# A change to a kernel

A Trainium2 kernel in raw Bass. Each change is traced through the code before it is run; then its result is given, and at the end why.

## The inputs

From the reference program:

~~~python
D_MODEL = 1024
BATCH = 1
SEQ = 1024
DEPTH = 1
DEC_BATCH = 8
DEC_SEQ = 1
PAST_LEN = 1024
PAGE_SIZE = 128
DIL_GROUPS = ((128, 1), (512, 4), (2048, 16))
N_GROUPS = len(DIL_GROUPS)
HEADS_PER_GROUP = 4
ATT_HEADS = N_GROUPS * HEADS_PER_GROUP
ATT_HEAD_DIM = 64
ATT_WIDTH = ATT_HEADS * ATT_HEAD_DIM
ATT_OUT_WIDTH = HEADS_PER_GROUP * ATT_HEAD_DIM
ALIBI_EXP = 8.0
DN_HEADS = 4
DN_HEAD_DIM = 128
DN_WIDTH = DN_HEADS * DN_HEAD_DIM
DN_CONV = 4
DN_CHUNK = 64
DT_MIN = 1e-3
DT_MAX = 1e-1
D_FF = 2816
FFN_CONV = 3
DEEPNORM_ALPHA = (2 * DEPTH) ** 0.25
DEEPNORM_BETA = (8 * DEPTH) ** -0.25
LN_EPS = 1e-5
RMS_EPS = 1e-6
OFF_DN_QKV = 3 * ATT_WIDTH
OFF_DN_Z = OFF_DN_QKV + 3 * DN_WIDTH
OFF_DN_BETA = OFF_DN_Z + DN_WIDTH
OFF_DN_A = OFF_DN_BETA + DN_HEADS
OFF_GATE = OFF_DN_A + DN_HEADS
IN_WIDTH = OFF_GATE + 2 * D_MODEL
kernel_name = 'hybrid_dilated_attn_gated_deltanet_convffn_deepnorm_step'
~~~

The reference program's inputs, by name, type and shape:

~~~text
x_prompt: float32 [1, 1024, 1024]
x_sample: float32 [8, 1, 1024]
cache_kv_w128: float32 [1, 8, 128, 2, 4, 64]
cache_kv_w512: float32 [1, 8, 512, 2, 4, 64]
cache_kv_w2048: float32 [1, 8, 1024, 2, 4, 64]
state_dn_conv: float32 [1, 8, 3, 1536]
state_dn_S: float32 [1, 8, 4, 128, 128]
state_ffn_conv: float32 [1, 8, 2, 2816]
w_in: float32 [1, 1024, 6408]
w_dn_conv: float32 [1, 4, 1536]
dn_a_log: float32 [1, 4]
dn_dt_bias: float32 [1, 4]
dn_onorm_w: float32 [1, 128]
w_att_out: float32 [1, 256, 1024]
w_dn_out: float32 [1, 512, 1024]
w_o: float32 [1, 1024, 1024]
ln1_g: float32 [1, 1024]
ln1_b: float32 [1, 1024]
w_up: float32 [1, 1024, 5632]
w_ffn_conv: float32 [1, 3, 2816]
b_ffn_conv: float32 [1, 2816]
w_down: float32 [1, 2816, 1024]
ln2_g: float32 [1, 1024]
ln2_b: float32 [1, 1024]
~~~

## The kernel

This version passes the check below. Parts that the changes do not touch are left out, as marked.

~~~python
import numpy as np
import concourse.bass as bass
from concourse import mybir
from contextlib import ExitStack
F32 = mybir.dt.float32
F32R = mybir.dt.float32r
ALU = mybir.AluOpType
ACT = mybir.ActivationFunctionType
AX = mybir.AxisListType
P = 128
D_MODEL, SEQ, SAMPLES = 1024, 1024, 8
D_FF = 2816
DIL = ((128, 1), (512, 4), (2048, 16))
GROUPS, HPG, HD = 3, 4, 64
ATT_W = GROUPS * HPG * HD
DN_H, DN_D = 4, 128
TOK = SEQ + SAMPLES
THIRDS = 3
TW = TOK // THIRDS
# ... lines 20 to 27 left out
NEG = -1e30
# ... lines 29 to 34 left out
BLOCKS = 8
TILES = SEQ // P
# ... lines 37 to 59 left out
HB = P // 2
QB = HB // 2
# ... lines 62 to 64 left out
def build(nc, I, O):
    ctx = ExitStack()
    with ctx:
        def sem(name):
            return ctx.enter_context(nc.semaphore(name))
        def held(stack, name, shape, dt=F32):
            return stack.enter_context(nc.sbuf_tensor(name, shape, dt))
        att_scr = nc.dram_tensor("att_scr", [GROUPS, SEQ, HPG * 66], F32).ap()
# ... lines 73 to 78 stand in the diff
        wh = held(ctx, "wh", [P, 2, KT * P], F32R)
        wl = held(ctx, "wl", [P, 2, KT * P], F32R)
        cst = held(ctx, "cst", [P, C_END])
        ident = cst[:, C_ID:C_ID + P]
# ... lines 83 to 86 left out
        with early:
# ... lines 88 to 91 left out
            bias = held(early, "bias", [P, 4, 2, P])
# ... lines 93 to 98 left out
            pre = held(early, "pre", [P, 2, 3 + TOK])
            cb = held(early, "cb", [P, TOK])
            thb = held(early, "thb", [P, TOK])
# ... lines 102 to 109 left out
        with middle:
# ... lines 111 to 128 left out
            with ExitStack() as zone:
                Ew = held(zone, "Ew", [P, 4, P])
                sqk, sqq = (held(zone, n, [P, 4, P]) for n in ("sqk", "sqq"))
                kd, vp = (held(zone, n, [P, 2, 4, P]) for n in ("kd", "vp"))
            held(middle, "room", [P, 4 * TOK - 4 * P])
            gth = held(middle, "gth", [P, 2, TOK])
            dqk = held(middle, "dqk", [P, 2, 8, P])
            dv = held(middle, "dv", [P, 4, P])
            zin = held(middle, "zin", [P, 4, P])
            rn = held(middle, "rn", [P, 12, DN_H])
            dcst = held(middle, "dcst", [P, D_END])
            cf = held(middle, "cf", [P, 5, DN_H * TILES])
            onh = held(middle, "onh", [P, 1])
            part = ExitStack()
            with part:
# ... lines 144 to 146 left out
                of = held(part, "of", [P, 4, P])
                ATm = held(part, "ATm", [P, 2, 4 * P])
                us, XT, S = (held(part, n, [P, 4 * P]) for n in ("us", "XT", "S"))
                Xw, Loff, Yw = (held(part, n, [P, 4, HB]) for n in ("Xw", "Loff", "Yw"))
# ... lines 151 to 156 stand in the diff
            with part:
                sS = held(part, "sS", [P, DN_H, SAMPLES, P])
                sin = held(part, "sin", [P, 16, SAMPLES])
                s64 = held(part, "s64", [P, 6, 64])
# ... lines 161 to 178 left out
        with ExitStack() as part:
            dwh = held(part, "dwh", [P, KT - 1, PIECES[-1] * P], F32R)
            dwl = held(part, "dwl", [P, KT - 1, PIECES[-1] * P], F32R)
            dws = held(part, "dws", [P, KT - 3, PIECES[-1] * P])
        U = ctx.enter_context(nc.psum_tensor("U", [P, 3, 512], F32))
        B34 = ctx.enter_context(nc.psum_tensor("B34", [P, 2, 512], F32))
# ... lines 185 to 191 stand in the diff
        w_hi, w_lo = sem("w_hi"), sem("w_lo")
        slice_done = sem("slice_done")
# ... lines 194 to 204 left out
        conv_step, conv_tanh, conv_out, conv_stored, tail_stored = (
            sem("conv_step"), sem("conv_tanh"), sem("conv_out"), sem("conv_stored"), sem("tail_stored"))
        small_step = sem("small_step")
        sample_rows = sem("sample_rows")
        samp_in, samp_pe, samp_act, samp_dve = sem("samp_in"), sem("samp_pe"), sem("samp_act"), sem("samp_dve")
        dcst_in, dn_in, z_in, att_in = sem("dcst_in"), sem("dn_in"), sem("z_in"), sem("att_in")
# ... lines 211 to 219 left out
        last_in = [sem(f"last_in{n}") for n in range(3)]
# ... lines 221 to 227 stand in the diff
        g_turned, g_stored, g_in = sem("g_turned"), sem("g_stored"), sem("g_in")
# ... lines 229 to 235 stand in the diff
        ks_done, r_ready, qs_taken, u_done, u_taken, od_done, o_ready, s_ready = (
            sem("ks_done"), sem("r_ready"), sem("qs_taken"), sem("u_done"), sem("u_taken"), sem("od_done"),
            sem("o_ready"), sem("s_ready"))
        o_squared, o_summed, o_rooted, on_ready, on_done, of_ready, of_high, of_low = (
            sem("o_squared"), sem("o_summed"), sem("o_rooted"), sem("on_ready"), sem("on_done"), sem("of_ready"),
# ... lines 241 to 255 left out
        def after(eng, s, n):
            if not (isinstance(n, int) and n <= 0):
                eng.wait_ge(s, n)
# ... lines 259 to 266 left out
            def link(self, ins):
                self.n += 1
                ins.then_inc(self.s, 1)
                self.eng.wait_ge(self.s, self.base + self.n)
# ... lines 271 to 305 left out
        QUARTER = [slice(n * QB, (n + 1) * QB) for n in range(4)]
        def quarter_blocks(which=range(4)):
# ... lines 308 to 311 left out
        LEVELS = 6
        class Beside:
# ... lines 314 to 316 left out
            def run(self, n):
                end = min(self.c + n, QUARTERS * self.units)
                for c in range(self.c, end):
                    x, q = c // QUARTERS, c % QUARTERS
                    if q == 0:
                        self.start_unit(self.u + x, (self.par + x) % 2)
                    self.quarter(self.u + x, (self.par + x) % 2, q // 6, q % 6)
                self.c = end
            def rest(self):
                self.run(QUARTERS * self.units)
        def tiles():
            u = U_GATE + EARLY
# ... lines 329 to 335 stand in the diff
                    yield f, j, 2 * f + j
# ... lines 337 to 378 left out
        def _(sp):
            sp.dma_start(stage[:, 0, :], I["wu"][0]).then_inc(w_in[0], 16)
            for i, (a, b) in enumerate(X_PIECES):
                sp.dma_start(xraw[:, a:b, :], I["xT"][:, a:b, :]).then_inc(x_in[i], 16)
            sp.dma_start(stage[:, 1, :], I["wu"][1]).then_inc(w_in[1], 16)
            def load(u, par):
                sp.wait_ge(w_lo, u - 1)
                sp.dma_start(stage[:, par, :], I["wu"][bass.ds(u, 1)].squeeze(0)).then_inc(w_in[par], 16)
# ... lines 387 to 390 left out
            def next_bias(g):
                sp.wait_ge(biased, g * BLOCKS)
                sp.dma_start(bias[:], I["bias"][g]).then_inc(bias_in, 16)
                if g == 2:
                    sp.wait_ge(taken, ALL_QKV)
                    for grp in range(GROUPS):
                        keep = min(DIL[grp][0], SEQ)
                        sp.dma_start(O[f"kv{grp}"], qkv[:, GT[grp] + 2:GT[grp] + 6, SEQ - keep:TOK]).then_inc(
                            kv_stored, 16)
# ... lines 400 to 405 stand in the diff
                src = I[f"cache{g}"].rearrange("b (c j d) e -> (b c) j d e", c=16, d=DIL[g][1])
                sp.dma_start(dst[:, n], src[:, 4 * t:4 * t + 4, 0, 256 * a:256 * a + 256]).then_inc(sems, 16)
            for b, par, g, n, prev, kind in blocks_of(sp, next_bias):
                load(b + (U_BLK + 2), par)
                if isinstance(b, int) and b in (2 * BLOCKS + 4, 2 * BLOCKS + 5):
                    sp.wait_ge(kv_stored, 48)
                    for m in ((0, 1) if b == 2 * BLOCKS + 4 else (2, 3, 4)):
                        cached(m, keys, samp_in)
# ... lines 414 to 419 stand in the diff
                        sp.wait_ge(sample_rows, 2)
                        sp.dma_start(dn_scr[0:12, :, SEQ:TOK].rearrange("f p b -> p f b"), sacc[:, 1]).then_inc(
# ... lines 422 to 424 left out
                if g == 0:
                    sp.dma_start(att_scr[0][bass.ds(b * P, P), :], src).then_inc(o_stored[par], 16)
                elif g == 1:
                    dst = att_scr[1].rearrange("(i d) c -> d i c", d=4)
                    sp.dma_start(dst[bass.ds(n[0], 1), par * P:(par + 1) * P, :].squeeze(0), src).then_inc(
                        o_stored[par], 16)
                else:
                    dst = att_scr[2].rearrange("(i d) c -> d i c", d=16)
                    for r in range(2):
                        sp.dma_start(dst[bass.ds(n * 2 + r, 1)].squeeze(0), src[64 * r:64 * r + 64, :]).then_inc(
# ... lines 435 to 440 stand in the diff
            sp.wait_ge(pv_done, 24)
            sp.wait_ge(conv_out, 17)
# ... lines 443 to 445 left out
            def gate_out(u, par):
                sp.wait_ge(taken, (u + 1) * 3)
                sp.dma_start(gate_scr[bass.ds(u - U_GATE, 1)].squeeze(0), gth[:, par, :]).then_inc(gate_stored[par], 16)
# ... lines 449 to 464 stand in the diff
            decays(0)
# ... lines 466 to 469 left out
            for i, u, units in tiles():
# ... lines 471 to 476 left out
                if i > 0:
# ... lines 478 to 492 stand in the diff
            def gates_of(f, par):
                sp.dma_start(gates[:, par, :, :], gate_scr[bass.ds(f * 2, 2)].rearrange("g p t -> p g t")).then_inc(
# ... lines 495 to 497 left out
            sp.dma_start(sin[:], dn_scr[:, :, SEQ:TOK].rearrange("f p b -> p f b")).then_inc(ds_in, 16)
            for h in range(DN_H):
                sp.dma_start(sS[:, h], I["sS"][:, h]).then_inc(state_in[h], 16)
# ... lines 501 to 629 left out
        def _(pe):
# ... lines 631 to 743 left out
            for n in range(18):
                dst = (B34, B56, B7)[n // 8]
                dst = dst[0:SAMPLES, n % 8 // 4, n % 4 * P:(n % 4 + 1) * P] if n < 16 else \
# ... lines 747 to 777 left out
            pe.wait_ge(samp_dve, 4)
# ... lines 779 to 790 left out
            pe.wait_ge(samp_dve, 5)
# ... lines 792 to 796 left out
            heads = [(h, slice(h * P, (h + 1) * P)) for h in range(DN_H)]
# ... lines 798 to 809 stand in the diff
                for h, c in heads:
                    nc.tensor.matmul(B34[:, 0, c], dqk[:, t % 2, 4 + h, :], S[:, c], start=True, stop=True)
                for h, c in heads:
                    ins = nc.tensor.matmul(B34[:, 1, c], dqk[:, t % 2, h, :], S[:, c], start=True, stop=True)
                ins.then_inc(ks_done, 1)
            def updates(t):
                pe.wait_ge(r_ready, t + 1)
                pe.wait_ge(xt_ready, (t + 1) * (LEVELS + 1))
                pe.wait_ge(xt_diag, (t + 1) * 2)
                for h, c in heads:
                    ins = nc.tensor.matmul(B34[:, 0, c], XT[:, c], us[:, c], start=True, stop=True)
                ins.then_inc(u_done, 1)
# ... lines 822 to 827 stand in the diff
                    ins = nc.tensor.matmul(B34[:, 0, c], kd[:, t % 2, h, :], us[:, c], start=True, stop=True)
                ins.then_inc(od_done, 1)
# ... lines 830 to 842 stand in the diff
                    state_read(TILES - 1)
                    beside.run(5)
                    updates(TILES - 1)
                    beside.run(3)
                    outputs(TILES - 1)
# ... lines 848 to 861 stand in the diff
                    ins = nc.tensor.matmul(B34[:, 1, c], dqk[:, i % 2, 4 + h, :], dqk[:, i % 2, h, :], start=True,
                                           stop=True)
# ... lines 864 to 870 stand in the diff
                beside.run(f_x)
                for lv in range(LEVELS):
# ... lines 873 to 879 stand in the diff
                        for h, n, r, c in quarter_blocks():
                            ins = nc.tensor.matmul(B56[r, 1, c], Lb[(lv + 1) % 2][r, h, :], X[r, h, :], start=True,
# ... lines 882 to 904 left out
                    if lv not in (1, 5) or i == 0 and lv == 1:
                        beside.run(f_level[lv] + (2 if i == 0 and lv in (1, 3, 4) else 0))
# ... lines 907 to 913 stand in the diff
                        ins.then_inc(z_done, 1)
# ... lines 915 to 1124 left out
        def _(act):
# ... lines 1126 to 1144 left out
            act.dma_start(bias[:], I["bias"][0]).then_inc(bias_in, 16)
# ... lines 1146 to 1152 left out
            nc.scalar.activation(babuf[:, 2], babuf[:, 0], ACT.Tanh, scale=0.5).then_inc(ba_act, 1)
            nc.scalar.activation(babuf[:, 4], babuf[:, 3], ACT.Exp, scale=-1.0).then_inc(ba_act, 1)
# ... lines 1155 to 1158 left out
            for b, par, g, n, prev, kind in blocks_of(act):
# ... lines 1160 to 1162 left out
                def take_part(j):
                    if kind == "att":
                        take(u, j, qkv[:, bass.ds(u, 1), third(j)].squeeze(1))
# ... lines 1166 to 1171 stand in the diff
                after(act, pv_done, b)
                nc.scalar.activation(vtok[:, par, :], B7[:, 0:256], ACT.Copy).then_inc(v_taken, 1)
# ... lines 1174 to 1176 left out
                for slot in range(HPG):
                    h = (slot % 2) * 2 + slot // 2
                    ins = nc.scalar.activation(pb[:, slot, 0:parts, :], sb[:, slot, 0:parts, :], ACT.Exp,
                                               bias=nmax[:, slot:slot + 1], accum_out=obuf[:, par, h, 64:65])
# ... lines 1181 to 1184 left out
                if parts == 2:
                    src, dst = B56[:, :, :], pts[:].rearrange("p (a c) k -> p a (c k)", a=2)
                else:
                    src = B56[:].rearrange("p a (c t k) -> p a c t k", t=2, k=P)[:, :, :, 0, :]
                    dst = pts[:].rearrange("p (a c t) k -> p a c t k", a=2, t=2)[:, :, :, 0, :]
                nc.scalar.activation(dst, src, ACT.Copy).then_inc(pt_taken, 1)
                take_part(2)
                if kind != "att":
                    f = b - BLOCKS
                    after(act, conv_stored, f * 16)
                if kind == "dn":
                    act.wait_ge(conv_step, f * CONV_STEPS + CONV_STEPS)
# ... lines 1197 to 1202 stand in the diff
                        nc.scalar.activation(sacc[:, 1], sacc[:, 0], ACT.Tanh, scale=0.5).then_inc(sample_rows, 1)
            def start_unit(u, par):
                high(u + 1, 1 - par)
            def quarter(u, par, j, c):
                if c == 5:
# ... lines 1208 to 1210 left out
                    nc.scalar.activation(gth[:, par, third(j)], U[:, j, 0:TW], ACT.Tanh, scale=0.5).then_inc(taken, 1)
# ... lines 1212 to 1220 left out
            nc.scalar.activation(sq[:, :, 0, :], sq[:, :, 0, :], ACT.Copy, scale=HD ** -0.5).then_inc(samp_act, 1)
# ... lines 1222 to 1227 left out
            nc.scalar.activation(gT[:], B56[0:DN_H * TILES, 0, 0:P], ACT.Copy).then_inc(g_turned, 1)
# ... lines 1229 to 1232 left out
            nc.scalar.activation(onh[:], cst[:, C_ON:C_ON + 1], ACT.Copy, scale=0.5).then_inc(cf_act, 1)
            beside.run(S_FILLS[2])
            act.wait_ge(samp_pe, 5)
            act.wait_ge(samp_dve, 3)
# ... lines 1237 to 1239 left out
            def decay_of(t):
                act.wait_ge(decay_sum, t + 1)
                for h in range(DN_H):
# ... lines 1243 to 1248 stand in the diff
            beside.run(S_FILLS[4])
# ... lines 1250 to 1255 stand in the diff
                after(act, of_low, t)
                for h in range(DN_H):
                    ins = nc.scalar.activation(of[:, h, :], B34[:, 1, h * P:(h + 1) * P], ACT.Identity, bias=0.0,
                                               scale=cf[:, 1, t * DN_H + h:t * DN_H + h + 1])
                ins.then_inc(qs_taken, 1)
# ... lines 1261 to 1266 stand in the diff
            def out_high(t):
                act.wait_ge(of_ready, t + 1)
                nc.scalar.activation(oh[:, 2:6, t * P:(t + 1) * P], of[:], ACT.Copy).then_inc(of_high, 1)
# ... lines 1270 to 1280 stand in the diff
                    beside.run(5)
                    update_of(TILES - 1)
                    beside.run(3)
                    out_squares(TILES - 1)
# ... lines 1285 to 1294 stand in the diff
                beside.run(f_mask)
                act.wait_ge(x_done, i + 1)
                nc.scalar.activation(X[:], four(B56[:, 0, 0:4 * QB]), ACT.Copy).then_inc(x_taken, 1)
                beside.run(f_x)
                for lv in range(LEVELS):
                    act.wait_ge(y_done, i * LEVELS + (lv + 1))
                    if lv < LEVELS - 1:
                        nc.scalar.activation(Y[:], four(B56[:, 1, 0:4 * QB]), ACT.Copy).then_inc(y_taken, 1)
                    else:
                        nc.scalar.activation(Yw[HI], four(B56[HI, 1, 0:4 * HB]), ACT.Copy).then_inc(y_taken, 1)
                    if lv == LEVELS - 2:
                        act.wait_ge(x_added, i * (LEVELS - 1) + lv)
                        act.wait_ge(xt_ready, i * (LEVELS + 1) + (lv + 1))
# ... lines 1308 to 1320 left out
                    beside.run(f_level[lv] + (2 if i == 0 and lv in (1, 3, 4) else 0))
# ... lines 1322 to 1334 stand in the diff
            nc.scalar.activation(babuf[0:SAMPLES, 6, TILES, :], babuf[0:SAMPLES, 1, TILES, :], ACT.Exp).then_inc(
                ds_act, 1)
            beside.run(3)
            act.wait_ge(ds_in, 16)
            nc.scalar.activation(s64[:, 0, :], sin[:, 0:8, :].rearrange("p h b -> p (h b)"), ACT.Square,
                                 scale=0.5).then_inc(ds_act, 1)
            beside.run(10)
            act.wait_ge(ds_o, 1)
            nc.scalar.activation(s64[:, 0, 0:32], B7[:, 0:32], ACT.Square).then_inc(ds_act, 1)
            beside.rest()
            act.wait_ge(of_ready, TILES + 1)
            nc.scalar.activation(oh[:, 2:6, SEQ:TOK], sof[:], ACT.Copy).then_inc(of_high, 1)
            def merge_high(f):
                for j in range(THIRDS):
                    act.wait_ge(merged, f * 3 + (j + 1))
                    nc.scalar.activation(xh[:, bass.ds(f, 1), third(j)].squeeze(1), cc[:, third(j)], ACT.Copy,
                                         scale=0.5).then_inc(m_high, 1)
# ... lines 1352 to 1354 left out
            def square(f, j, s, count):
                act.wait_ge(used, count)
                dst = power[:, third(j)] if f == 0 else ab[:, s % 3 * TW:(s % 3 + 1) * TW]
                nc.scalar.activation(dst, acc[:, f, third(j)], ACT.Square).then_inc(ln_sq, 1)
            def affine(ln, j, q):
                act.wait_ge(ln_cent, (ln * THIRDS + j) * PAIRS + q + 1)
                for f in (2 * q, 2 * q + 1):
                    g, b = (C_G1, C_B1) if ln == 0 else (C_G2, C_B2)
                    ins = nc.scalar.activation(acc[:, f, third(j)], acc[:, f, third(j)], ACT.Identity,
                                               bias=cst[:, b + f:b + f + 1], scale=cst[:, g + f:g + f + 1])
# ... lines 1365 to 1397 left out
            for n, f0, u0, before in pieces():
                for p, par, i in ffn_tiles(act, f0, n):
# ... lines 1400 to 1410 left out
                    nc.scalar.activation(gl[:], cc[:], ACT.Gelu_apprx_tanh,
                                         bias=cst[:, bass.ds(F + C_FFB, 1)]).then_inc(f_gelu, 1)
# ... lines 1413 to 1439 left out
        def _(dve):
# ... lines 1441 to 1492 left out
            for b, par, g, n, prev, kind in blocks_of(dve):
# ... lines 1494 to 1512 left out
                after(dve, o_taken, b)
                nc.vector.tensor_reduce(nmax[:], sb[:, :, 0:parts, :], AX.XY, ALU.max, negate=True).then_inc(maxed, 1)
# ... lines 1515 to 1520 stand in the diff
                    dnw = [cst[:, bass.ds(f * 4 + (C_DNW + i), 1)] for i in range(4)]
                    dve.wait_ge(conv_out, f + 1)
# ... lines 1523 to 1610 left out
            nc.vector.tensor_tensor(ol[:, 0:2, SEQ:TOK], B34[:, 1, 0:2 * SAMPLES].rearrange("p (n b) -> p n b", n=2),
                                    oh[:, 0:2, SEQ:TOK].bitcast(F32), ALU.subtract).then_inc(ao_low, 1)
# ... lines 1613 to 1617 left out
            dve.wait_ge(dcst_in, 16)
# ... lines 1619 to 1625 stand in the diff
            def coefs(t):
                th = slice(t * DN_H, (t + 1) * DN_H)
                return [cf[:, n, th] for n in range(4)]
            def key_norms(t):
                dve.wait_ge(squared, t * 2 + 1)
                dn.link(nc.vector.tensor_reduce(small(0), sqk[:], AX.X, ALU.add))
                nc.vector.tensor_scalar(small(1), small(0), RMS_EPS, None, ALU.add).then_inc(k_summed, 1)
                dve.wait_ge(k_summed, t + 1)
                dn.link(nc.vector.reciprocal(small(3), small(1)))
# ... lines 1635 to 1669 stand in the diff
                dve.wait_ge(ks_done, t + 1)
                dn.link(nc.vector.tensor_tensor(heads4(S[:]), heads4(S[:]), per_head(coefs(t)[2]), ALU.mult))
            def new_state(t):
# ... lines 1673 to 1675 left out
                nc.vector.tensor_tensor(of[:], of[:], AT4, ALU.add).then_inc(o_ready, 1)
            def out_norms(t):
                dve.wait_ge(o_squared, t + 1)
                dn.link(nc.vector.tensor_reduce(small(8), sqq[:], AX.X, ALU.add))
                nc.vector.scalar_tensor_tensor(small(9), small(8), 1.0 / DN_D, small(6 + t % 2), ALU.mult, ALU.add).then_inc(
                    o_summed, 1)
            def out_scaled(t):
                dve.wait_ge(o_rooted, t + 1)
                nc.vector.tensor_tensor(of[:], of[:], per_head(small(10)), ALU.mult).then_inc(on_ready, 1)
# ... lines 1685 to 1695 stand in the diff
                    out_gated(TILES - 2)
# ... lines 1697 to 1702 left out
                    out_gated(TILES - 1)
                    out_low(TILES - 1)
# ... lines 1705 to 1713 stand in the diff
                        after(dve, y_done, i * LEVELS + lv)
                        dn.link(nc.vector.tensor_tensor(Lb[lv % 2][:], LTq[:], lev(lv + 2), ALU.mult))
                    if lv == 0:
                        late_masks(i)
                    if lv < LEVELS - 1:
                        dve.wait_ge(z_done, i * (LEVELS - 1) + (lv + 1))
                        if lv < LEVELS - 2:
                            nc.vector.tensor_tensor(X[:], X[:], four(B56[:, 0, 0:4 * QB]), ALU.add).then_inc(x_added, 1)
                        else:
                            r = QUARTER[1]
                            nc.vector.tensor_copy(Xw[r, :, 0:QB], four(B56[r, 0, 0:4 * QB])).then_inc(x_added, 1)
                    dve.wait_ge(zt_done, i * LEVELS + (lv + 1))
                    if lv < LEVELS - 2:
                        nc.vector.tensor_tensor(XTq[:], XTq[:], four(B7[:, 0:4 * QB]), ALU.add).then_inc(xt_ready, 1)
                    elif lv == LEVELS - 2:
# ... lines 1729 to 1732 left out
                        ins.then_inc(xt_ready, 1)
# ... lines 1734 to 1766 left out
                    out_norms(i - 1)
# ... lines 1768 to 1773 stand in the diff
            by_b = lambda ap: ap.unsqueeze(1).to_broadcast([SAMPLES, SAMPLES, DN_H])
            eye8 = ident[0:SAMPLES, 0:SAMPLES].unsqueeze(2).to_broadcast([SAMPLES, SAMPLES, DN_H])
# ... lines 1776 to 1791 left out
            def group_of(n):
                h, b0 = n // 2, n % 2 * 4
                col = h * SAMPLES + b0
# ... lines 1795 to 1801 stand in the diff
            for n in range(8):
# ... lines 1803 to 1816 left out
            nc.vector.scalar_tensor_tensor(sof[:], sof[:], onh[:], sin[:, 12:16, :], ALU.mult, ALU.mult).then_inc(
# ... lines 1818 to 1948 left out
def layout(x):
# ... lines 1950 to 1963 left out
        for kind in kinds:
# ... lines 1965 to 2006 left out
    bias = np.full((3, P, 4, 2, P), NEG, f)
# ... lines 2008 to 2045 left out
def gather(r):
    y = r["y"].transpose(2, 1, 0).reshape(TOK, D_MODEL)
    heads = (2, HPG, HD)
# ... lines 2049 to 2054 left out
    dn = r["dnconv"].transpose(2, 1, 0).reshape(3 + SAMPLES, 12 * P)
# ... lines 2056 to 2066 left out
    ins = {name[3:]: nc.dram_tensor(name, a.shape, mybir.dt.from_np(a.dtype), kind="ExternalInput").ap()
           for name, a in arrays.items()}
# ... lines 2069 to 2073 left out
~~~

## The check

Each version is built for the chip and then run in the instruction-level simulator with its race detector on. The run must end, and the outputs must be finite and agree with the reference within bounds. A version can fail by a data race, a semaphore race, a deadlock, NaN or inf, wrong values, a read of memory that it has not written, or a refusal by the build. The simulator fills memory that was never written with NaN and refuses most reads of bytes that still belong to an earlier tile.

## Change 1, to the kernel above

~~~diff
--- before.py
+++ after.py
@@ -73,6 +73,7 @@
         dn_scr = nc.dram_tensor("dn_scr", [16, P, TOK], F32).ap()
         g_scr = nc.dram_tensor("g_scr", [TILES, DN_H * P], F32).ap()
         gate_scr = nc.dram_tensor("gate_scr", [16, P, TOK], F32).ap()
+        tok_scr = nc.dram_tensor("tok_scr", [12, SEQ, P], F32).ap()
         xh = held(ctx, "xh", [P, KT, TOK], F32R)
         xl = held(ctx, "xl", [P, KT, TOK], F32R)
         stage = held(ctx, "stage", [P, 2, KT * P])
@@ -151,6 +152,7 @@
                 LTq, XTq, Lo32, X, Y = (held(part, n, [P, 4, QB]) for n in ("LTq", "XTq", "Lo32", "X", "Y"))
                 Lb = [held(part, f"Lb{n}", [P, 4, QB]) for n in range(2)]
                 gT = held(part, "gT", [DN_H * TILES, P])
+                qkt = held(part, "qkt", [P, 8, P])
                 four = lambda ap: ap.rearrange("p (h k) -> p h k", h=4)
                 XTf = four(XT[:])
             part = ExitStack()
@@ -185,7 +187,8 @@
         B56 = ctx.enter_context(nc.psum_tensor("B56", [P, 2, 512], F32))
         B7 = ctx.enter_context(nc.psum_tensor("B7", [P, 512], F32))
         consts_in, wba_in, wba_split = sem("consts_in"), sem("wba_in"), sem("wba_split")
-        x_in = [sem(f"x_in{i}") for i in range(4)]
+        piece_in = [sem(f"piece_in{i}") for i in range(4)]
+        x_in, state_in = piece_in, piece_in
         x_hi, x_lo = sem("x_hi"), sem("x_lo")
         zeroed = sem("zeroed")
         w_in = [sem("w_in0"), sem("w_in1")]
@@ -221,7 +224,6 @@
         ds_in, ds_pe, ds_act, ds_dve, ds_scaled, ds_prod, ds_new, ds_o = (
             sem(n) for n in ("ds_in", "ds_pe", "ds_act", "ds_dve", "ds_scaled", "ds_prod", "ds_new", "ds_o"))
         half_set = sem("half_set")
-        state_in = [sem(f"state_in{h}") for h in range(DN_H)]
         values_in = sem("values_in")
         ss_ready, rs_ready = sem("ss_ready"), sem("rs_ready")
         cf_pe, cf_dve, cf_act = sem("cf_pe"), sem("cf_dve"), sem("cf_act")
@@ -229,7 +231,9 @@
         decay_sum, decay_exp, decay_weighted = sem("decay_sum"), sem("decay_exp"), sem("decay_weighted")
         front_done = sem("front_done")
         squared, k_summed, k_rooted = sem("squared"), sem("k_summed"), sem("k_rooted")
-        side_ready = sem("side_ready")
+        kd_ready, vp_ready, at_ready = sem("kd_ready"), sem("vp_ready"), sem("at_ready")
+        rows_turned, kq_in, v_in = sem("rows_turned"), sem("kq_in"), sem("v_in")
+        turned_stored = [sem("turned_stored0"), sem("turned_stored1")]
         lb_ready, xt_ready, xt_diag = sem("lb_ready"), sem("xt_ready"), sem("xt_diag")
         x_done, x_taken, y_done, y_taken, z_done, x_added, zt_done = (
             sem("x_done"), sem("x_taken"), sem("y_done"), sem("y_taken"), sem("z_done"), sem("x_added"), sem("zt_done"))
@@ -329,7 +333,7 @@
             for i, n in enumerate(BESIDE_TILE):
                 yield i, u, n
                 u += n
-        FILLS = {1: (0, 2, 4, 1, (2, 0, 2, 0, 0, 2), 2), 2: (2, 4, 6, 2, (2, 1, 2, 1, 1, 3), 4)}
+        FILLS = {1: (0, 0, 4, 1, (2, 0, 2, 0, 0, 2), 2), 2: (0, 0, 8, 2, (2, 1, 2, 1, 1, 3), 4)}
         def mix_slices():
             for f in range(KT):
                 for j in (0, 1):
@@ -400,6 +404,12 @@
             def rows_out(f, n):
                 sp.wait_ge(conv_out, f + 2)
                 sp.dma_start(dn_scr[bass.ds(f, 1), :, 0:n].squeeze(0), thb[:, 0:n]).then_inc(conv_stored, 16)
+            def turned_out(f, par):
+                sp.wait_ge(rows_turned, f + 1)
+                for q in range(4):
+                    dst = tok_scr[bass.ds(f, 1)].squeeze(0).rearrange("(n t) (q e) -> q t n e", t=QB, e=QB)[q]
+                    sp.dma_start(dst, pre[QUARTER[q], par, 3:3 + SEQ].rearrange("t (n e) -> t n e", e=QB)).then_inc(
+                        turned_stored[par], 16)
             def cached(n, dst, sems):
                 g, t = ((0, 0), (0, 1), (2, 0), (1, 0), (1, 1))[n]
                 a = dst is vals
@@ -414,6 +424,8 @@
                 if kind != "att" and not (isinstance(b, int) and b == BLOCKS):
                     first_z = isinstance(b, int) and b == 2 * BLOCKS + 4
                     rows_out(b - (BLOCKS + 1), SEQ if kind == "dn" or first_z else TOK)
+                    if kind == "dn" or first_z:
+                        turned_out(b - (BLOCKS + 1), 1 - par)
                     if isinstance(b, int) and b == 2 * BLOCKS + 5:
                         sp.wait_ge(conv_step, 12 * CONV_STEPS + SAMPLE_STEPS)
                         sp.dma_start(O["dnconv"], tails[:]).then_inc(tail_stored, 16)
@@ -435,6 +447,8 @@
                             o_stored[par], 16)
             rows_out(2 * BLOCKS - 1, TOK)
             sp.wait_ge(conv_stored, 16 * 16)
+            for par in (0, 1):
+                sp.wait_ge(turned_stored[par], 64 * 6)
             sp.wait_ge(tail_stored, 32)
             for par in (0, 1):
                 sp.wait_ge(o_stored[par], 16 * (4 + 4 + 8))
@@ -449,16 +463,19 @@
             def qk_rows(t):
                 sp.dma_start(dqk[:, t % 2], dn_scr[0:8, :, t * P:(t + 1) * P].rearrange("f p t -> p f t")).then_inc(
                     dn_in, 16)
-            def v_rows(t):
-                sp.dma_start(dv[:], dn_scr[8:12, :, t * P:(t + 1) * P].rearrange("f p t -> p f t")).then_inc(dn_in, 16)
+            def kq_turned(t):
+                sp.dma_start(qkt[:], tok_scr[0:8, t * P:(t + 1) * P, :].rearrange("f t e -> t f e")).then_inc(kq_in, 16)
+            def v_turned(t):
+                sp.dma_start(dv[:], tok_scr[8:12, t * P:(t + 1) * P, :].rearrange("f t e -> t f e")).then_inc(v_in, 16)
             def decays(t):
                 sp.dma_start(ET[:].rearrange("p h q -> p (h q)"), g_scr[t:t + 1, :].to_broadcast([P, DN_H * P])).then_inc(
                     g_in, 16)
             load(U_GATE + 2, 0)
             for n in range(SK // 4):
                 cached(n, vals, values_in)
+            kq_turned(0)
             qk_rows(0)
-            v_rows(0)
+            v_turned(0)
             sp.wait_ge(g_turned, 1)
             sp.dma_start(g_scr.rearrange("t (h q) -> (t h) q", h=DN_H), gT[:]).then_inc(g_stored, 16)
             sp.wait_ge(g_stored, 16)
@@ -478,15 +495,18 @@
                     after(sp, of_ready, i - 1)
                     sp.dma_start(zin[:], dn_scr[12:16, :, (i - 1) * P:i * P].rearrange("f p t -> p f t")).then_inc(z_in, 16)
                 if i + 1 < TILES:
-                    sp.wait_ge(front_done, i * 4 + 2)
-                    v_rows(i + 1)
                     sp.wait_ge(decay_weighted, i + 1)
                     decays(i + 1)
                     after(sp, ks_done, i)
                     qk_rows(i + 1)
+                    sp.wait_ge(kd_ready, i + 1)
+                    kq_turned(i + 1)
                 for x in range(1, units):
                     gate_out(u + x - 1, (u + x - 1) % 2)
                     load(u + x + 2, (u + x) % 2)
+                if i + 1 < TILES:
+                    sp.wait_ge(vp_ready, i + 1)
+                    v_turned(i + 1)
                 gate_out(u + units - 1, (u + units - 1) % 2)
             sp.wait_ge(s_ready, TILES + 1)
             sp.dma_start(O["pS"], S[:]).then_inc(state_stored, 16)
@@ -798,12 +818,12 @@
             def turned(t):
                 pe.wait_ge(on_ready, t + 1)
                 for h, c in heads:
-                    ins = nc.tensor.transpose(B34[:, 1, c], of[:, h, :], ident)
+                    ins = nc.tensor.transpose(B7[:, c], of[:, h, :], ident)
                 ins.then_inc(on_done, 1)
             def state_read(t):
                 pe.wait_ge(s_ready, t + 1)
                 if t + 1 < TILES:
-                    pe.wait_ge(side_ready, t * 3 + 6)
+                    pe.wait_ge(at_ready, t + 2)
                 else:
                     pe.wait_ge(ao_low, TILES + 1)
                     pe.wait_ge(of_ready, TILES - 1)
@@ -822,6 +842,7 @@
             def outputs(t):
                 pe.wait_ge(u_taken, t + 1)
                 pe.wait_ge(qs_taken, t + 1)
+                pe.wait_ge(kd_ready, t + 1)
                 for h, c in heads:
                     nc.tensor.matmul(B34[:, 1, c], ATm[:, t % 2, c], us[:, c], start=True, stop=True)
                 for h, c in heads:
@@ -830,13 +851,7 @@
             for i, u, units in tiles():
                 beside = Beside(u, u % 2, units, quarter, start_unit)
                 f_turn, f_keys, f_mask, f_x, f_level, f_scan = FILLS[units]
-                if i < TILES:
-                    pe.wait_ge(dn_in, 32 * i + 32)
-                    after(pe, xt_ready, i * (LEVELS + 1))
-                    for h, c in heads:
-                        ins = nc.tensor.transpose(B7[:, c], dqk[:, i % 2, 4 + h, :], ident)
-                    ins.then_inc(front_done, 1)
-                    beside.run(f_turn)
+                after(pe, xt_ready, i * (LEVELS + 1))
                 if i > 1:
                     turned(i - 2)
                 if i == TILES:
@@ -848,14 +863,9 @@
                     beside.rest()
                     turned(TILES - 1)
                     break
-                for h, c in heads:
-                    ins = nc.tensor.transpose(B56[:, 1, c], dv[:, h, :], ident)
-                ins.then_inc(front_done, 1)
-                for h, c in heads:
-                    ins = nc.tensor.transpose(B56[:, 0, c], dqk[:, i % 2, h, :], ident)
-                ins.then_inc(front_done, 1)
                 beside.run(f_keys)
-                after(pe, of_ready, i - 1)
+                pe.wait_ge(dn_in, 16 * i + 16)
+                after(pe, o_ready, i - 1)
                 pe.wait_ge(ao_low, i + 1)
                 for h, c in heads:
                     nc.tensor.matmul(B34[:, 0, c], dqk[:, i % 2, 4 + h, :], dqk[:, i % 2, 4 + h, :], start=True, stop=True)
@@ -864,7 +874,6 @@
                 ins.then_inc(front_done, 1)
                 beside.run(f_mask)
                 pe.wait_ge(xt_ready, i * (LEVELS + 1) + 1)
-                pe.wait_ge(squared, i * 2 + 2)
                 for h, n, r, c in quarter_blocks():
                     ins = nc.tensor.matmul(B56[r, 0, c], XTq[r, h, :], ident[r, r], start=True, stop=True)
                 ins.then_inc(x_done, 1)
@@ -873,7 +882,6 @@
                     if lv == 0:
                         pe.wait_ge(x_taken, i + 1)
                         pe.wait_ge(lb_ready, i + 1)
-                        pe.wait_ge(side_ready, i * 3 + 1)
                     else:
                         pe.wait_ge(x_added, i * (LEVELS - 1) + lv)
                     if lv < LEVELS - 2:
@@ -907,7 +915,7 @@
                     pe.wait_ge(y_taken, i * LEVELS + (lv + 1))
                     pe.wait_ge(xt_ready, i * (LEVELS + 1) + (lv + 1))
                     if lv == 0:
-                        pe.wait_ge(side_ready, i * 3 + 2)
+                        after(pe, of_ready, i - 1)
                     if lv < LEVELS - 2:
                         for h, n, r, c in quarter_blocks():
                             ins = nc.tensor.matmul(B56[r, 0, c], XTq[r, h, :], Y[r, h, :], start=True, stop=True)
@@ -1166,6 +1174,8 @@
                         return
                     if j == 0:
                         act.wait_ge(conv_out, b - BLOCKS)
+                        if kind == "dn" or isinstance(b, int) and b < 2 * BLOCKS + 6:
+                            after(act, turned_stored[par], (b - (BLOCKS + par)) * 32)
                     take(u, j, pre[:, par, 3 + j * TW:3 + (j + 1) * TW])
                 take_part(0)
                 act.wait_ge(v_done, b + 1)
@@ -1197,6 +1207,7 @@
                     nc.scalar.activation(thb[:, 0:SEQ], cb[:, 0:SEQ], ACT.Tanh, scale=0.5).then_inc(conv_tanh, 1)
                 elif kind == "z":
                     act.wait_ge(taken, u * 3 + 3)
+                    act.wait_ge(rows_turned, 12)
                     nc.scalar.activation(thb[:], pre[:, par, 3:3 + TOK], ACT.Tanh, scale=0.5).then_inc(conv_tanh, 1)
                     if isinstance(b, int) and b == 2 * BLOCKS + 4:
                         act.wait_ge(conv_step, 12 * CONV_STEPS + SAMPLE_STEPS)
@@ -1243,6 +1254,10 @@
                     ins = nc.scalar.activation(ET[:, h, :], ET[:, h, :], ACT.Exp,
                                                bias=cf[:, 4, t * DN_H + h:t * DN_H + h + 1])
                 ins.then_inc(decay_exp, 1)
+            def squares(t):
+                act.wait_ge(kq_in, 16 * t + 16)
+                nc.scalar.activation(sqk[:], qkt[:, 4:8, :], ACT.Square, scale=0.5).then_inc(squared, 1)
+                nc.scalar.activation(qkt[:, 0:4, :], qkt[:, 0:4, :], ACT.Square, scale=0.5).then_inc(squared, 1)
             act.wait_ge(cf_dve, 2)
             decay_of(0)
             beside.run(S_FILLS[3])
@@ -1250,6 +1265,8 @@
             act.wait_ge(samp_pe, 7)
             osp = B34[:, 1, 0:2 * SAMPLES].rearrange("p (n b) -> p n b", n=2)
             nc.scalar.activation(oh[:, 0:2, SEQ:TOK], osp, ACT.Copy).then_inc(ao_high, 1)
+            act.wait_ge(samp_dve, 5)
+            squares(0)
             beside.rest()
             def decayed_out(t):
                 act.wait_ge(ks_done, t + 1)
@@ -1261,6 +1278,19 @@
             def update_of(t):
                 act.wait_ge(u_done, t + 1)
                 nc.scalar.activation(us[:], B34[:, 0, :], ACT.Copy, scale=-1.0).then_inc(u_taken, 1)
+            def key_sides(t):
+                act.wait_ge(decay_weighted, t + 1)
+                for h in range(DN_H):
+                    ins = nc.scalar.activation(kd[:, t % 2, h, :], qkt[:, 4 + h, :], ACT.Identity, bias=0.0,
+                                               scale=rn[:, 11, h:h + 1])
+                ins.then_inc(kd_ready, 1)
+            def value_sides(t):
+                act.wait_ge(k_rooted, t + 1)
+                act.wait_ge(v_in, 16 * t + 16)
+                for h in range(DN_H):
+                    ins = nc.scalar.activation(vp[:, t % 2, h, :], dv[:, h, :], ACT.Identity, bias=0.0,
+                                               scale=rn[:, 2, h:h + 1])
+                ins.then_inc(vp_ready, 1)
             def out_squares(t):
                 act.wait_ge(o_ready, t + 1)
                 nc.scalar.activation(sqq[:], of[:], ACT.Square).then_inc(o_squared, 1)
@@ -1270,11 +1300,6 @@
             for i, u, units in tiles():
                 beside = Beside(u, u % 2, units, quarter, start_unit)
                 f_turn, f_keys, f_mask, f_x, f_level, f_scan = FILLS[units]
-                if i < TILES:
-                    act.wait_ge(front_done, i * 4 + 1)
-                    nc.scalar.activation(sqk[:].rearrange("p h k -> p (h k)"), B7[:, :], ACT.Square, scale=0.5).then_inc(
-                        squared, 1)
-                    beside.run(f_turn)
                 if i == TILES:
                     out_high(TILES - 2)
                     decayed_out(TILES - 1)
@@ -1285,10 +1310,6 @@
                     beside.rest()
                     out_high(TILES - 1)
                     break
-                act.wait_ge(front_done, i * 4 + 3)
-                after(act, o_summed, i - 1)
-                nc.scalar.activation(sqq[:].rearrange("p h k -> p (h k)"), B56[:, 0, :], ACT.Square, scale=0.5).then_inc(
-                    squared, 1)
                 if i > 1:
                     out_high(i - 2)
                 beside.run(f_keys)
@@ -1322,13 +1343,19 @@
                     if lv == 0:
                         act.wait_ge(ae_ready, i + 1)
                         nc.scalar.activation(amx[:, 1:4, :], amx[:, 1:4, :], ACT.Exp).then_inc(ae_exp, 1)
+                    if lv == 2:
+                        key_sides(i)
                     if lv == 3 and i + 1 < TILES:
                         decay_of(i + 1)
+                    if lv == 4:
+                        value_sides(i)
                 if i > 0:
                     out_squares(i - 1)
                 act.wait_ge(ao_done, i + 1)
                 nc.scalar.activation(oh[:, 0:2, i * P:(i + 1) * P], B34[:, 0, 0:256].rearrange(
                     "p (n k) -> p n k", n=2), ACT.Copy).then_inc(ao_high, 1)
+                if i + 1 < TILES:
+                    squares(i + 1)
                 beside.rest()
             beside = Beside(U_BRANCH - BESIDE_SAMPLES, (U_BRANCH - BESIDE_SAMPLES) % 2, BESIDE_SAMPLES, quarter, start_unit)
             beside.run(12)
@@ -1515,6 +1542,9 @@
                 if kind != "att" and not (isinstance(b, int) and b == BLOCKS):
                     first_z = isinstance(b, int) and b == 2 * BLOCKS + 4
                     silu(b - 1, 1 - par, "dn" if kind == "dn" or first_z else "z")
+                    if kind == "dn" or first_z:
+                        dve.wait_ge(conv_out, b - (BLOCKS - 1))
+                        nc.vector.transpose(pre[:, 1 - par, 3:3 + SEQ], thb[:, 0:SEQ]).then_inc(rows_turned, 1)
                 if kind == "dn":
                     f = b - BLOCKS
                     cv.item(f, CONV_STEPS)
@@ -1619,7 +1649,7 @@
             dn = Steps(dve, dn_step)
             heads4 = lambda ap: ap.rearrange("p (h k) -> p h k", h=DN_H)
             per_head = lambda ap: ap.unsqueeze(2).to_broadcast([P, DN_H, P])
-            LT4, AT4, q4, v4, k4 = (heads4(x) for x in (B34[:, 0, :], B34[:, 1, :], B56[:, 0, :], B56[:, 1, :], B7[:, :]))
+            LT4, AT4, ON4 = (heads4(x) for x in (B34[:, 0, :], B34[:, 1, :], B7[:, :]))
             fourth = lambda c: dcst[:, c:c + QB].unsqueeze(1).to_broadcast([P, DN_H, QB])
             lev = lambda n: fourth(D_LEV + n * QB)
             small = lambda n: rn[:, n, :]
@@ -1635,35 +1665,34 @@
                 dn.link(nc.vector.scalar_tensor_tensor(small(4), small(3), 0.25, babuf[:, 0, t, :], ALU.mult, ALU.mult))
             def query_norms(t):
                 dve.wait_ge(squared, t * 2 + 2)
-                dn.link(nc.vector.tensor_reduce(small(5), sqq[:], AX.X, ALU.add))
+                dn.link(nc.vector.tensor_reduce(small(5), qkt[:, 0:4, :], AX.X, ALU.add))
                 dn.link(nc.vector.tensor_scalar(small(6 + t % 2), small(5), 4.0 * DN_D * RMS_EPS,
                                                 4.0 * DN_D * RMS_EPS * RMS_EPS, ALU.mult, ALU.add))
             def masks(t):
                 eg, ekd = coefs(t)[1], coefs(t)[3]
                 dve.wait_ge(decay_exp, t + 1)
+                nc.vector.tensor_tensor(small(11), small(4), ekd, ALU.mult)
                 nc.vector.tensor_tensor(Ew[:], ET[:], per_head(small(4)), ALU.mult).then_inc(decay_weighted, 1)
+                if t > 1:
+                    out_gated(t - 2)
                 dve.wait_ge(decay_weighted, t + 1)
-                dve.wait_ge(front_done, t * 4 + 4)
+                dve.wait_ge(front_done, t + 1)
                 for r in QUARTER:
                     ins = nc.vector.tensor_tensor(LTq[r], LT4[r, :, r], Ew[r, :, r], ALU.mult)
                 dn.link(ins)
                 dn.link(nc.vector.tensor_tensor(XTq[:], LTq[:], lev(0), ALU.mult))
                 nc.vector.tensor_tensor(XTq[:], XTq[:], fourth(D_IDQ), ALU.add).then_inc(xt_ready, 1)
                 nc.vector.tensor_tensor(Lb[1][:], LTq[:], lev(1), ALU.mult).then_inc(lb_ready, 1)
-                dve.wait_ge(k_rooted, t + 1)
-                dve.wait_ge(front_done, t * 4 + 2)
-                nc.vector.tensor_tensor(vp[:, t % 2], v4, per_head(small(2)), ALU.mult).then_inc(side_ready, 1)
-                dn.link(nc.vector.tensor_tensor(small(7 + 4), small(4), ekd, ALU.mult))
-                nc.vector.tensor_tensor(kd[:, t % 2], k4, per_head(small(11)), ALU.mult).then_inc(side_ready, 1)
                 for n in (0, 2):
                     r, c = QUARTER[n], QUARTER[n + 1]
                     nc.vector.scalar_tensor_tensor(Lo32[r], LT4[r, :, c], -1.0, Ew[r, :, c], ALU.mult, ALU.mult)
             def late_masks(t):
                 nc.vector.scalar_tensor_tensor(Loff[LO], LT4[LO, :, HB:P], -1.0, Ew[LO, :, HB:P], ALU.mult, ALU.mult)
-                nc.vector.tensor_tensor(heads4(ATm[:, t % 2]), AT4, Ew[:], ALU.mult).then_inc(side_ready, 1)
+                nc.vector.tensor_tensor(heads4(ATm[:, t % 2]), AT4, Ew[:], ALU.mult).then_inc(at_ready, 1)
             def residual(t):
                 eg = coefs(t)[1]
                 dve.wait_ge(ks_done, t + 1)
+                dve.wait_ge(vp_ready, t + 1)
                 dn.link(nc.vector.tensor_tensor(heads4(us[:]), LT4, per_head(eg), ALU.mult))
                 nc.vector.tensor_tensor(heads4(us[:]), heads4(us[:]), vp[:, t % 2], ALU.subtract).then_inc(r_ready, 1)
             def decayed_state(t):
@@ -1685,11 +1714,12 @@
             def out_gated(t):
                 dve.wait_ge(on_done, t + 1)
                 dve.wait_ge(z_in, t * 16 + 16)
-                nc.vector.scalar_tensor_tensor(of[:], AT4, onh[:], zin[:], ALU.mult, ALU.mult).then_inc(of_ready, 1)
+                nc.vector.scalar_tensor_tensor(of[:], ON4, onh[:], zin[:], ALU.mult, ALU.mult).then_inc(of_ready, 1)
             def out_low(t):
                 dve.wait_ge(of_high, t + 1)
                 nc.vector.tensor_tensor(ol[:, 2:6, t * P:(t + 1) * P], of[:], oh[:, 2:6, t * P:(t + 1) * P].bitcast(F32),
                                         ALU.subtract).then_inc(of_low, 1)
+            key_norms(0)
             for i, _, _ in tiles():
                 if i == TILES:
                     out_scaled(TILES - 2)
@@ -1705,9 +1735,6 @@
                     break
                 if i > 1:
                     out_scaled(i - 2)
-                key_norms(i)
-                if i > 1:
-                    out_gated(i - 2)
                 masks(i)
                 for lv in range(LEVELS):
                     if lv + 2 < LEVELS - 1:
@@ -1768,6 +1795,8 @@
                 dve.wait_ge(ao_high, i + 2)
                 nc.vector.tensor_tensor(ol[:, 0:2, i * P:(i + 1) * P], B34[:, 0, 0:256].rearrange(
                     "p (n k) -> p n k", n=2), oh[:, 0:2, i * P:(i + 1) * P].bitcast(F32), ALU.subtract).then_inc(ao_low, 1)
+                if i + 1 < TILES:
+                    key_norms(i + 1)
             dve.wait_ge(of_low, TILES)
             dve.wait_ge(ds_in, 16)
             dve.wait_ge(ds_act, 2)
@@ -1795,7 +1824,7 @@
                 return sS[:, h, b0:b0 + 4, :], lambda part, base: across(s64[:, part, base + col:base + col + 4])
             def decayed(n):
                 state, by = group_of(n)
-                dve.wait_ge(state_in[n // 2], 16)
+                dve.wait_ge(state_in[n // 2], 32)
                 st.link(nc.vector.tensor_tensor(state, state, by(3, 32), ALU.mult))
                 nc.vector.tensor_tensor(sdv[:, n % 2], same(ident), by(5, 0), ALU.mult).then_inc(ds_scaled, 1)
             decayed(0)
~~~

### Trace

1. Hunks in order.
 - DRAM `tok_scr` and SBUF `qkt` (4 KiB per partition, end of the first `part`) are new.
 - `x_in` and `state_in` become one list, `piece_in`. `side_ready` splits into `kd_ready`, `vp_ready`, `at_ready`. `rows_turned`, `kq_in`, `v_in`, `turned_stored[2]` are new.
 - `FILLS` gives zero turn and key fills.
 - SP gains `turned_out`, `kq_turned`, `v_turned`; `v_rows` goes.
 - PE: `turned` moves from `B34[:,1]` to `B7`, three front transposes go, waits change.
 - ACT: waits on `turned_stored` and `rows_turned`; `squares`, `key_sides`, `value_sides` added.
 - DVE: `nc.vector.transpose` of `thb` into `pre`; `key_norms` runs one tile ahead; `out_gated` moves into `masks`; `state_in` wait becomes 32.

2. Does the block transpose give token rows? The Trainium skill's VectorE page says this path transposes 32×32 blocks independently, SBUF to SBUF. So `pre[32q+t, 32n+e]` = `thb[32q+e, 32n+t]`: channel 32q+e, token 32n+t. `turned_out` writes partitions t of quarter q with view `"(n t) (q e) -> q t n e"`, so token 32n+t, channel 32q+e. The values land correctly, and the four DMAs cover all of `[SEQ, P]`.

3. Is `thb` complete when turned, and kept until then? The wait `conv_out >= b-(BLOCKS-1)` with f=b-9 equals f+2, the value `rows_out` waits for. The next ACT write of `thb` in a `dn` block waits `conv_step` f*CONV_STEPS+CONV_STEPS, counted by DVE work placed after the transpose. The z path has no such step and gains `act.wait_ge(rows_turned, 12)`, which f=11's transpose at b=20 meets. Ordered.

4. Is `pre` overwritten while the turned rows leave? A take at block b waits `turned_stored[par] >= (b-(8+par))*32`. With block parity as par: b=8 gives 0; b=9 gives 0; b=10 gives 64, the four DMAs of f=0; b=11 gives 64 for f=1; b=19 gives 320 for f=1,3,5,7,9; b=20 and 21 give 384, all six. From b=22 the buffer held z, so no wait is needed. The att_scr[1] store, `n[0], par * P`, fits par following b. Only full totals are awaited, and the next four on that semaphore follow the wait, so the sharing hazard of in-flight DMAs does not arise. The three columns 0:3 and those past 3+SEQ stay untouched.

5. Could `turned_out` block SP in a cycle? It needs DVE's transpose in the same block, which needs the previous block's tanh and silu and DVE's earlier waits of the block, none of which needs a later SP transfer. No cycle.

6. Shared `piece_in`. Each member gets 16 from the x pieces and 16 from `sS[:, h]`. The state DMA is issued after the tile loop, far behind anything that consumed x, so a wait for 16 cannot be met by it. `decayed` waits 32, both increments. Closed.

7. `tok_scr` read: SP waits `turned_stored` at `64 * 6` for both parities before `kq_turned(0)`. It is fully written.

8. `qkt` refill. `kq_turned(i+1)` waits `kd_ready >= i+1`, so ACT's `squares(i)` and `key_sides(i)` are finished. DVE's `query_norms(i)` also reads `qkt[:, 0:4, :]`. Is that read ordered before the refill? `kd_ready` follows ACT's lv 2, which follows `y_done` of lv 2, and that follows `x_added` of lv 1 on DVE. The read is safe if the call precedes that X add. The call stands in a left-out stretch, so its place is not decided here.

9. In-place square: keys use `qkt[4+h]` unsquared for `kd` and squared into `sqk`; queries are needed squared only. Scale 0.5 matches the removed activations. `squares(0)` waits `samp_dve` 5 and follows `samp_pe` 7 before writing `sqk`.

10. `kd` and `vp`. Scale `rn[:, 11]` is written just before the `Ew` instruction that increments `decay_weighted`; ACT waits on that, and DVE is strict FIFO. `rn[:, 2]` is behind `k_rooted`. `key_norms(i+1)` runs after DVE's `ao_high >= i+2`, which follows `value_sides(i)` on ACT, so `rn[:, 2]` is not replaced early. PE `outputs` waits `kd_ready`, DVE `residual` waits `vp_ready`. The two slots are rewritten at i+2, after the readers of i+1.

11. `dv`: `v_turned(i+1)` waits `vp_ready >= i+1`. `dqk`: `dn_in` now counts 16 per tile: 16, 64 at i=3, 128 at i=7, matching `16 * i + 16`. Refill still waits `ks_done >= i`.

12. `B7`. At tile i, `xt_ready >= i*7` frees it, `turned(i-2)` writes, `out_gated` reads and brings `of_ready` to i-1. PE waits that at lv 0 before the first Z, and the products read into `XTq` use Y, so they come later. At the end, `turned(7)` waits `on_ready` 8, which DVE issues after `out_gated(6)`. The sample ACT work that feeds PE sits behind `out_high(7)` and its `of_ready` 8. No bank conflict shows.

13. `B34[:,1]` no longer holds turned rows. The key products wait `o_ready >= i-1`, the add that reads outputs(i-2). `B34[:,0]` is behind `ao_low`. `at_ready >= t+2` replaces count t*3+6, and for t=6 it is 8, the last. `B56`: the dropped `squared` and `side_ready` waits guarded only the removed transposes.

14. Deadlock over the moved pieces? DVE in `masks(i)`: Ew, then `out_gated(i-2)` needs PE `turned(i-2)`, which needs `out_scaled(i-2)` issued earlier, and `z_in` from SP's previous trip. SP in trip i needs `decay_weighted` i+1, `ks_done` i, `kd_ready` i+1, all reachable without its later DMAs. `squares(i+1)` needs `kq_in`, issued before the gate transfers; `value_sides(i)` needs `v_in` from trip i-1. `gate_out` of the last unit comes after `vp_ready`, needed only in a later trip. `FILLS` is used alike on PE and ACT, and `rest()` completes each count. No cycle.

15. Space and overlay: `qkt` adds 4 KiB; the total cannot be formed. Its DMA follows the waits for `conv_out` 17, `pv_done` and the stores, so early tiles are retired as far as shown. The later sample tiles follow `s_ready` TILES+1, which follows `kd_ready` through `outputs(7)`.

16. Weighing: the counts, buffer reuse and bank moves all close on printed lines. The riskiest access is the refill of `qkt` against `query_norms(i)`, closed for ACT by `sp.wait_ge(kd_ready, i + 1)` and for DVE only through the `x_added` chain if the call is early. If that failed it would be a data race. No printed line shows a fault, so the forecast is a pass.

Verdict before the run: it passes the check (chance of passing: 69 in 100).

### Result

The version passed the check. It also gave the right result on a Trainium2 chip.

## Why change 1 passed

A near version failed with a semaphore race:

~~~text
SemaphoreRace: SP (I-199) increments semaphore 214:turned_stored from 64 to 80 and is not ordered after Activation (I-16723)'s wait for it >= 64, which can be met by SP (I-159) (incremented it to 16), SP (I-160) (incremented it to 32), SP (I-161) (incremented it to 48), SP (I-162) (incremented it to 64) and also by SP (I-160) (incremented it to 32), SP (I-161) (incremented it to 48), SP (I-162) (incremented it to 64) and this update: on hardware the wait may pass after either.
~~~

From that version to this one:

~~~diff
--- before.py
+++ after.py
@@ -233,5 +233,6 @@
         squared, k_summed, k_rooted = sem("squared"), sem("k_summed"), sem("k_rooted")
         kd_ready, vp_ready, at_ready = sem("kd_ready"), sem("vp_ready"), sem("at_ready")
-        rows_turned, turned_stored, kq_in, v_in = sem("rows_turned"), sem("turned_stored"), sem("kq_in"), sem("v_in")
+        rows_turned, kq_in, v_in = sem("rows_turned"), sem("kq_in"), sem("v_in")
+        turned_stored = [sem("turned_stored0"), sem("turned_stored1")]
         lb_ready, xt_ready, xt_diag = sem("lb_ready"), sem("xt_ready"), sem("xt_diag")
         x_done, x_taken, y_done, y_taken, z_done, x_added, zt_done = (
@@ -409,5 +410,5 @@
                     dst = tok_scr[bass.ds(f, 1)].squeeze(0).rearrange("(n t) (q e) -> q t n e", t=QB, e=QB)[q]
                     sp.dma_start(dst, pre[QUARTER[q], par, 3:3 + SEQ].rearrange("t (n e) -> t n e", e=QB)).then_inc(
-                        turned_stored, 16)
+                        turned_stored[par], 16)
             def cached(n, dst, sems):
                 g, t = ((0, 0), (0, 1), (2, 0), (1, 0), (1, 1))[n]
@@ -447,5 +448,6 @@
             rows_out(2 * BLOCKS - 1, TOK)
             sp.wait_ge(conv_stored, 16 * 16)
-            sp.wait_ge(turned_stored, 64 * 12)
+            for par in (0, 1):
+                sp.wait_ge(turned_stored[par], 64 * 6)
             sp.wait_ge(tail_stored, 32)
             for par in (0, 1):
@@ -1174,5 +1176,5 @@
                         act.wait_ge(conv_out, b - BLOCKS)
                         if kind == "dn" or isinstance(b, int) and b < 2 * BLOCKS + 6:
-                            after(act, turned_stored, (b - (BLOCKS + 1)) * 64)
+                            after(act, turned_stored[par], (b - (BLOCKS + par)) * 32)
                     take(u, j, pre[:, par, 3 + j * TW:3 + (j + 1) * TW])
                 take_part(0)
@@ -1206,4 +1208,5 @@
                 elif kind == "z":
                     act.wait_ge(taken, u * 3 + 3)
+                    act.wait_ge(rows_turned, 12)
                     nc.scalar.activation(thb[:], pre[:, par, 3:3 + TOK], ACT.Tanh, scale=0.5).then_inc(conv_tanh, 1)
                     if isinstance(b, int) and b == 2 * BLOCKS + 4:
~~~

The place that could most easily break is the reuse of `pre` while its turned rows are still leaving by DMA. Four transfers per head of channels add 16 each, so one turn of a buffer adds 64. In this version each parity has its own semaphore: `turned_stored[par], 16` counts, and `after(act, turned_stored[par], (b - (BLOCKS + par)) * 32)` waits. For b = 10 that is 64, the sum of everything issued on that semaphore so far. The next four transfers on it come from the same half of `pre` after the take that follows the wait, so none of them can help to meet it.

The near version kept one `turned_stored` for both halves and waited `(b - (BLOCKS + 1)) * 64`, also 64 at b = 10. The message shows the fault: SP (I-159) to (I-162) belong to the first group, while SP (I-199), which takes the count from 64 to 80 and so is the fifth transfer, the first of the next group from the other half, is ordered neither after Activation (I-16723)'s wait nor after those four increments. Three of the first four plus I-199 also make 64. The rule is in the message, and the skill's DMA page gives a way to keep it: one semaphore per in-flight slot. The near version also lacked `act.wait_ge(rows_turned, 12)`; no run shows that omission alone failing (not run).

The trace in hindsight. The forecast was right. Step 4 decided it: the counts 64, 64 and 384 recount correctly, and it saw that no later transfer shares the wait. Step 3 gave the reason for `act.wait_ge(rows_turned, 12)`.

Step 13 is false in "the dropped `squared` and `side_ready` waits guarded only the removed transposes": `side_ready` `i * 3 + 2` also ordered DVE's write of `kd` before `outputs` reads it on PE, which `pe.wait_ge(kd_ready, t + 1)` now does. Its other task, the read of `k4`, did belong to a removed transpose, but in B7 and not in B56. The count `t * 3 + 6` was not dropped: it counted DVE's read of `AT4` for `ATm`, and `at_ready` replaces it, as the step says.

Step 8 left the place of `query_norms` to left-out lines, so step 16 goes too far in saying that buffer reuse all closes on printed lines; the passing run settles that for the simulated schedule. Step 15 left the space total open; the build settles it.

To carry over. When a change adds DMA stores from a double buffer, check that each half has its own semaphore, or that the other half's increments are ordered after the wait or after the increments it counts, so that an increment for the other half cannot meet the wait that frees this one.
